# Two attention and mixture-of-experts layers, then a state-space and pooling block

A Trainium2 kernel in raw Bass, and a series of changes to it. Each change is traced through the code, then its result is given.

The kernel is written as five lanes, one per engine queue, each a list of instructions and semaphore waits that is played in order. Every counted instruction adds one to its engine's semaphore, `do` returns the running count as a mark, and `after=` turns marks into waits; each DMA adds 16 to a named semaphore. Most weights stream on the sync queue into six ring slots; all of these but `w_ada` are split by ACT and DVE into a high and a low part and enter PE as three matmuls per tile. `Rotation` hands out PSUM banks and SBUF tiles together with the marks of their last users. The last block moves data through DRAM scratch tensors to change layouts and reuses columns of one SBUF arena for many tensors.

## The inputs

The reference program's inputs, by name, type and shape:

~~~text
x: float32 [1, 512, 1024]
c: float32 [1, 1024]
w_ada: float32 [2, 1024, 6144]
b_ada: float32 [2, 6144]
norm_mix: float32 [2, 1024]
norm_ffn: float32 [2, 1024]
rel_bias: float32 [32, 48]
a_w_in: float32 [1, 1024, 9216]
a_w_out: float32 [1, 1024, 1024]
a_q_norm: float32 [1, 64]
a_k_norm: float32 [1, 64]
b_w_in: float32 [1, 1024, 3088]
b_f_bias: float32 [1, 16]
b_w_out: float32 [1, 1024, 1024]
b_q_norm: float32 [1, 64]
b_k_norm: float32 [1, 64]
router_group_w: float32 [2, 1024, 4]
router_group_b: float32 [2, 4]
router_expert_w: float32 [2, 1024, 16]
router_expert_b: float32 [2, 16]
w_gate: float32 [2, 16, 1024, 256]
w_up: float32 [2, 16, 1024, 256]
w_down: float32 [2, 16, 256, 1024]
norm_g_2: float32 [1, 1024]
w_in_2: float32 [1, 1024, 4096]
b_in_2: float32 [1, 4096]
ssm_log_dt_2: float32 [1, 32]
ssm_lam_re_2: float32 [1, 32, 64]
ssm_lam_im_2: float32 [1, 32, 64]
ssm_b_re_2: float32 [1, 32, 64, 16]
ssm_b_im_2: float32 [1, 32, 64, 16]
ssm_c_re_2: float32 [1, 32, 16, 64]
ssm_c_im_2: float32 [1, 32, 16, 64]
ssm_d_2: float32 [1, 512]
ssm_w_glu_2: float32 [1, 512, 512]
ssm_b_glu_2: float32 [1, 512]
pool_w_2: float32 [1, 4, 128, 128]
pool_scale_2: float32 [1, 512]
w_branch_a_2: float32 [1, 512, 1024]
w_branch_b_2: float32 [1, 512, 1024]
w_out_2: float32 [1, 1024, 1024]
final_norm_g_2: float32 [1024]
~~~

## The kernel

This version passes the check below. Parts that the changes do not touch are left out, as marked.

~~~python
from contextlib import ExitStack
import numpy as np
import concourse.bass as bass
from concourse import mybir
F32 = mybir.dt.float32
F32R = mybir.dt.float32r
ALU = mybir.AluOpType
ACT = mybir.ActivationFunctionType
AX = mybir.AxisListType.X
P = 128
SEQ = 512
D = 1024
KT = D // P
TB = SEQ // P
HD = 64
HEADS = D // HD
PAIRS = HEADS // 2
GROUPS = 3
DILATION = (1, 4, 16)
N_EXP = 16
EPG = 4
FF = D // 4
EPS = 1e-6
NEG = -1.0e30
UNIT = KT * P
SLOTS = 6
SPLITS = 3
ARENA = 23616
DIAG = (384, 256, 64)
DIAG_AT = (0, 384, 640)
SSM_W = 512
SG = 32
SC = 16
SP_ = 64
ST = SG * SP_ // P
CH = 8
NCH = SEQ // CH
ADA_AFTER = ((1, 1, 0), (2, 1, 1), (2, 1, 1))
POOL_WINDOWS = (2, 4, 8, 16)
COLS = {}
# ... lines 41 to 49 left out
N_COLS = _columns()
# ... lines 51 to 61 left out
        def expert(e):
            return [(f"w_{x}{layer}", 2 * e + n) for n in range(2) for x in ("gate", "up")]
# ... lines 64 to 78 left out
class Lane:
    def __init__(self, sem):
        self.sem, self.count, self.steps, self.reached = sem, 0, [], {}
    def wait(self, marks):
        for mark in marks:
# ... lines 84 to 86 left out
            if self.reached.get(sem.name, 0) < value:
                self.reached[sem.name] = value
                self.steps.append((None, (sem, value), {}, None))
    def do(self, instruction, *args, after=(), signal=True, **kw):
        self.wait(after)
        if not signal:
            self.steps.append((instruction, args, kw, None))
            return None
        self.count += 1
        self.steps.append((instruction, args, kw, (self.sem, 1)))
        return (self.sem, self.count)
    def last(self):
        return (self.sem, self.count) if self.count else None
# ... lines 100 to 108 left out
    def __init__(self, tiles):
        self.tiles, self.users, self.n = tiles, [[] for _ in tiles], -1
    def take(self):
        self.n += 1
        i = self.n % len(self.tiles)
        users, self.users[i] = self.users[i], []
        return i, self.tiles[i], users
    def used(self, i, *marks):
        self.users[i] += marks
def build(nc, a, out):
    ctx = ExitStack()
    with ctx:
        def sb(name, shape, dt=F32):
            return ctx.enter_context(nc.sbuf_tensor(name, shape, dt))
        def sem(name):
            return ctx.enter_context(nc.semaphore(name))
        bank = [ctx.enter_context(nc.psum_tensor(f"bank{i}", [P, 512], F32)) for i in range(8)]
        pe, act, dve, pool = (Lane(sem(f"{n}_done")) for n in ("pe", "act", "dve", "pool"))
        sp = Lane(sem("sp_unused"))
        V, S, T, G = nc.vector, nc.scalar, nc.tensor, nc.gpsimd
        dma_count = {}
        def dma(lane, engine, dst, src, s, after=()):
            lane.wait(after)
            dma_count[s.name] = dma_count.get(s.name, 0) + 16
            lane.steps.append((engine.dma_start, (dst, src), {}, (s, 16)))
            return (s, dma_count[s.name])
        def everything():
            return [lane.last() for lane in (pe, act, dve, pool)]
        def phase():
            marks = everything()
            for lane in (pe, act, dve, pool):
                lane.wait(marks)
# ... lines 141 to 174 left out
        def cut(at, shape):
            n = int(np.prod(shape))
            assert at + n <= ARENA, (at, n)
            names = "abcd"[:len(shape)]
            v = arena[:, at:at + n]
            if len(shape) > 1:
                v = v.rearrange(f"p ({' '.join(names)}) -> p {' '.join(names)}",
                                **{k: s for k, s in zip(names, shape)})
            return v
        def col(name, i=0, n=1):
            return cols[:, COLS[name][0] + i:COLS[name][0] + i + n]
        s_cols, s_const, s_x, s_bias, s_scratch, s_out = (sem(n) for n in (
            "columns_loaded", "constants_loaded", "x_loaded", "bias_rows", "scratch_moved", "out_stored"))
        cols_in = dma(sp, nc.sync, cols[:, :], a["cols"], s_cols)
        for dst, src in ((ident, "ident"), (halves, "halves"), (ones, "ones")):
            const_in = dma(pool, G, dst[:, :], a[src], s_const)
        x_in = dma(act, S, x[:, :, :], a["x"], s_x)
        slots = Rotation([ring[:, i, :] for i in range(SLOTS)])
        order = weight_order()
        loaded, splits = [], []
        high_free = [[] for _ in range(SPLITS)]
        def is_ada(n):
            return order[n][0].startswith("w_ada")
        def load_next():
            assert len(loaded) < SLOTS or len(loaded) - SLOTS in consumed
            name, unit = order[len(loaded)]
            i, tile, users = slots.take()
            loaded.append((i, tile, dma(sp, nc.sync, tile, a[name][unit], slot_sem[i], users)))
        consumed = set()
        split_n = [0, 0]
        def split_next():
            n = split_n[0]
            while n < len(order) and is_ada(n):
                splits.append(None)
                n += 1
            split_n[0] = n + 1
            if n >= len(order):
                return
            while len(loaded) <= n:
                load_next()
            i, tile, arrived = loaded[n]
            j = split_n[1] % SPLITS
            split_n[1] += 1
            high, low = w_high[:, j, :], w_low[:, j, :]
            m = act.do(S.activation, high, tile, ACT.Copy, after=[arrived, *high_free[j]])
            m = dve.do(V.tensor_tensor, low, tile, high.bitcast(F32), sub, after=[m, *high_free[j]])
            high_free[j] = []
            slots.used(i, m)
            consumed.add(n)
            splits.append((j, high, low, m))
        used_n = [0]
        def next_unit(name, unit):
            n = used_n[0]
            assert order[n] == (name, unit), (order[n], name, unit)
            used_n[0] += 1
            return n
        def matmuls(steps, after):
            pe.wait(after)
            for n, (o, w, m, start, stop) in enumerate(steps):
                mark = pe.do(T.matmul, o, w, m, start=start, stop=stop, signal=n == len(steps) - 1)
            return mark
        def transposes(steps, after):
            pe.wait(after)
            for n, (o, i) in enumerate(steps):
                mark = pe.do(T.transpose, o, i, ident[:i.shape[0], :i.shape[0]], signal=n == len(steps) - 1)
            return mark
        class Unit:
            def __init__(self, name, unit, ahead=2):
# ... lines 243 to 249 left out
                self.low = low.rearrange("p (k n) -> p k n", n=P)
            def times(self, o, moving, after=(), cols=range(KT), first=True, last=True, final=True):
                pe.wait([self.ready, *after])
                steps = []
                for n, k in enumerate(cols):
                    high, low, mark = moving(n)
                    pe.wait([mark])
                    for q, (w, m) in enumerate(((self.low, high), (self.high, low), (self.high, high))):
                        start = first and n == 0 and q == 0
                        stop = last and n == len(cols) - 1 and q == 2
                        end = n == len(cols) - 1 and q == 2
                        done = pe.do(T.matmul, o, w[:, k, :], m, start=start, stop=stop, signal=end)
                if final:
                    high_free[self.j] = [done]
                return done
        def linear(name, unit, moving, o, after):
            return Unit(name, unit).times(o, moving, after)
        def halve(value, high, low, after, dst_free=(), engine=None):
            m = act.do(S.activation, high, value, ACT.Copy, after=[*after, *dst_free])
            lane, e = engine or (dve, V)
            return lane.do(e.tensor_tensor, low, value, high.bitcast(F32), sub, after=[m, *dst_free])
        eps_set = dve.do(V.memset, eps[:, :], EPS)
        e1 = act.do(S.activation, ada_in[:, :], col("c", 0, KT), ACT.Exp, scale=-1.0, after=[cols_in])
        e2 = dve.do(V.tensor_scalar, ada_in[:, :], ada_in[:, :], 1.0, None, add, after=[e1, cols_in])
        e3 = dve.do(V.reciprocal, ada_in[:, :], ada_in[:, :], after=[e2])
        ada_ready = dve.do(V.tensor_tensor, ada_in[:, :], ada_in[:, :], col("c", 0, KT), mul, after=[e3])
        for i in range(4):
            gain_ready = dve.do(V.tensor_scalar, gain[:, i:i + 1], col("gains", i),
                                HD ** -0.5 if i % 2 == 0 else 1.0, None, mul)
        ada_prod = Rotation([cut(22016, [UNIT])])
        first_prod = Rotation([cut(UNIT * i, [UNIT]) for i in range(3)])
        ada_sum = Rotation([sb(f"ada_sum{i}", [P, P]) for i in range(2)])
        def ada_unit(layer, unit, banks, products=ada_prod, multiplier=(pool, G)):
            n = next_unit(f"w_ada{layer}", unit)
            while len(loaded) <= n:
# ... lines 285 to 297 left out
            si, part, su = ada_sum.take()
            m = dve.do(V.tensor_reduce, part[:, :], prod.rearrange("p (k n) -> p n k", n=P), AX, add,
                       after=[m, *su])
            products.used(pi, m)
            ada_pending.append((layer, unit, banks, si, part, m))
        ada_pending = []
        def ada_finish(keep=0):
            if len(ada_pending) <= keep:
                return None
            bi, b, users = ada_pending[0][2].take()
            todo, ada_pending[:] = ada_pending[:len(ada_pending) - keep], ada_pending[len(ada_pending) - keep:]
            for n, (layer, unit, banks, si, part, m) in enumerate(todo):
                done = matmuls([(b[:, n:n + 1], part[:, :], ones[:, 0:1], True, True)], [m, const_in, *users])
                ada_sum.used(si, done)
            for n, (layer, unit, banks, si, part, m) in enumerate(todo):
                mark = dve.do(V.tensor_tensor, mod[:, layer, unit:unit + 1], b[:, n:n + 1],
                              col("b_ada", 48 * layer + unit), add, after=[done])
            todo[0][2].used(bi, mark)
            return mark
        def inverse_root(width, summed):
            logged = act.do(S.activation, rs[:, :], bank[2][:, :], ACT.Ln, bias=eps[:, :],
                            scale=1.0 / width, after=[summed, eps_set, *rs_free])
            norm_free[:] = [logged]
            return act.do(S.activation, rs[:, :], rs[:, :], ACT.Exp, scale=-0.5, after=[logged])
        def ln_and_exp():
            act.do(S.preload_act_table_set, "natural_log_exp_and_others", signal=False)
        class Norm:
            def __init__(self):
                self.waiting, self.n = None, 0
            def feed(self, k, mark):
                i, tile, users = sq.take()
                squared = act.do(S.activation, tile[:, :], x[:, k, :], ACT.Square, after=[mark, *users])
                self.sum_up()
                self.waiting = (i, tile, squared)
            def sum_up(self):
                if self.waiting:
                    i, tile, squared = self.waiting
                    self.summed = matmuls([(bank[2][:, :], ones[:, :], tile[:, :], self.n == 0,
                                            self.n == KT - 1)], [squared, const_in, *norm_free])
                    sq.used(i, self.summed)
                    self.n += 1
                    self.waiting = None
            def scale(self):
                self.sum_up()
                assert self.n == KT
                rooted = act.do(S.activation, rs[:, :], bank[2][:, :], ACT.Sqrt, bias=eps[:, :],
                                scale=1.0 / D, after=[self.summed, eps_set, *rs_free])
                norm_free[:] = [rooted]
                return dve.do(V.reciprocal, rs[:, :], rs[:, :], after=[rooted])
            def apply(self, weight, shift, after, h_free=()):
                inverse = self.scale()
                while split_n[1] - sum(x is not None for x in splits[:used_n[0]]) < 2:
                    split_next()
                found = []
                for k in range(KT):
                    i, v, users = vals.take()
                    m = dve.do(V.scalar_tensor_tensor, v[:, :], x[:, k, :], weight(k), rs[:, :],
                               mul, mul, after=[inverse, *after, *users])
                    if shift is None:
                        m = halve(v[:, :], h_high[:, k, :], h_low[:, k, :], [m], h_free)
                    else:
                        m = act.do(S.activation, h_high[:, k, :], v[:, :], ACT.Identity, bias=shift(k),
                                   after=[m, *h_free])
                        m = dve.do(V.scalar_tensor_tensor, h_low[:, k, :], v[:, :], shift(k),
                                   h_high[:, k, :].bitcast(F32), add, sub, after=[m, *h_free])
                    vals.used(i, m)
                    found.append((h_high[:, k, :], h_low[:, k, :], m))
                rs_free[:] = [m]
                return found
        norm_free, rs_free = [], []
        def modulated(layer, half, norm, sums, after):
            sc = mod[:, layer, 24 * half + 8:24 * half + 16]
            m = dve.do(V.scalar_tensor_tensor, scale_in[:, :], sc, 1.0, col(norm, 8 * layer, 8),
                       add, mul, after=after)
            return sums.apply(lambda k: scale_in[:, k:k + 1],
                              lambda k: mod[:, layer, 24 * half + k:24 * half + k + 1], [m, *after])
        QK = [cut(at, [4, SEQ]) for at in (0, 2048)]
        prob = Rotation([cut(4096 + 512 * i, [SEQ]) for i in range(4)])
        probT = Rotation([cut(6144 + 512 * i, [SEQ]) for i in range(4)])
        raws = Rotation([cut(8192, [SEQ]), cut(23040, [SEQ])])
        mixed = cut(8704, [PAIRS, SEQ])
        bias2 = Rotation([cut(12800 + 1024 * i, [2, SEQ]) for i in range(2)])
        O = cut(14848, [2, GROUPS, SEQ])
# ... lines 381 to 385 left out
        def grouped(ap, g):
            if g == 0:
                return ap
            if g == 1:
                return ap.rearrange("p (n j) -> p j n", j=4)
            return ap.rearrange("p (n a j) -> p j a n", a=4, j=4)
# ... lines 392 to 398 left out
        class Projector:
            def __init__(self, layer, g, f, side, banks, h_in):
                self.layer, self.g, self.f, self.side = layer, g, f, side
                self.banks, self.h_in, self.ready, self.pending = banks, h_in, [], []
                self.unit = self.bank = None
# ... lines 404 to 440 left out
        def attention(layer, g, f, side, proj):
# ... lines 442 to 527 left out
            def values(c, hh):
# ... lines 529 to 538 left out
                if c == len(chunks) - 1 and hh == 1:
# ... lines 540 to 544 left out
                    o_done[g] = mark
            def widen(src):
                vi, v, vu = vals.take()
                wide = dve.do(V.tensor_copy, v[:, :].rearrange("p (t h n) -> p t h n", t=TB, h=2),
                              src[:, g, 2 * f:2 * f + 2, :].rearrange("p h t -> p t h").unsqueeze(3)
                              .broadcast_to([P, TB, 2, HD]), after=[stats_done[0], *vu])
                return vi, v, wide
            def spread(widened, dst):
                vi, v, wide = widened
                i, b, users = tr_banks.take()
                done = matmuls([(b[:, P * t:P * t + P], v[:, P * t:P * t + P], ident[:, :], True, True)
                                for t in range(TB)], [wide, *users])
                vals.used(vi, done)
                if dst is None:
                    return i, b, done
                m = act.do(S.activation, grouped(dst, g), straight(b[:, :], g), ACT.Copy,
                           after=[done, *rows_free])
                tr_banks.used(i, m)
                return m
            widened = []
            def widen_all():
                widened.extend(widen(src) for src in ((stat_m, stat_d) if layer == 0 else (stat_d,)))
            def rows():
                if layer == 0:
                    row_marks.append(spread(widened[0], m_rows[:, g, :]))
                    row_marks.append(spread(widened[1], d_rows[:, g, :]))
                    return
                i, b, done = spread(widened[0], None)
                vi, inverse, vu = vals.take()
                m = dve.do(V.reciprocal, inverse[:, :], b[:, :], after=[done, *vu])
                tr_banks.used(i, m)
                m = dve.do(V.tensor_tensor, mixed[:, f, :], mixed[:, f, :], inverse[:, :], mul,
                           after=[m, o_done[0]])
                vals.used(vi, m)
                mixed_done.append(m)
# ... lines 580 to 584 left out
                def step(*args, after=()):
                    return dve.do(V.tensor_tensor, *args, after=[dve.last(), *after])
# ... lines 587 to 590 left out
                def exponentials():
                    for j in range(GROUPS):
                        e = act.do(S.activation, m_rows[:, j, :], m_rows[:, j, :], ACT.Exp, after=[m])
                    deferred.append(lambda: combine(e))
# ... lines 595 to 630 left out
        cq_ready, head_rows = [None], {}
        def attend(layer, todo, h_in, extra):
            ln_and_exp()
            stages = []
            for n, (g, f) in enumerate([*todo, (None, None)]):
                if g is None:
                    mixed_in = []
                    ada_finish()
                    def mixed_halves(pairs):
                        for k in pairs:
                            m = halve(mixed[:, k, :], h_high[:, k, :], h_low[:, k, :],
                                      [mixed_done[k], projected])
                            mixed_in.append((h_high[:, k, :], h_low[:, k, :], m))
                    started = []
                    def start_unit(n, part):
                        if part == 0:
                            started.append((Unit(f"w_out{layer}", n, 2 - n), *proj_banks.take()))
# ... lines 648 to 682 left out
                stages = attention(layer, g, f, n % 2, proj)
        def project_out(name, x_gate, src, banks, started=()):
            sums = Norm()
            for n in range(KT):
                if n < len(started):
                    unit, i, b, users = started[n]
                    done = unit.times(b[:, :], lambda k: src(KT - 1), [], [KT - 1], first=False)
                else:
                    i, b, users = banks.take()
                    done = linear(name, n, src, b[:, :], users)
                if x_gate is None:
                    m = dve.do(V.tensor_tensor, x[:, n, :], x[:, n, :], b[:, :], add, after=[done])
                else:
                    m = dve.do(V.scalar_tensor_tensor, x[:, n, :], b[:, :], x_gate(n), x[:, n, :], mul,
                               add, after=[done])
                if n >= len(started):
                    banks.used(i, m)
                sums.feed(n, m)
            return sums
# ... lines 702 to 713 left out
        def load_bias(f):
            def diagonals(at, rows, width):
                return bass.AP(flat, at + 2 * f * 704, [[1, rows], [704, 2], [1, width]])
            ti, tile, after = bias2.take()
            dma(act, S, tile[:, :, 0:256], diagonals(DIAG_AT[0], P, 256), s_table, [stored, cleared, *after])
            m = dma(act, S, tile[:, :, 256:384], diagonals(DIAG_AT[1], P, P), s_table)
            for q in range(4):
                m = dma(act, S, tile[32 * q:32 * q + 32, :, 480 - 32 * q:512 - 32 * q],
                        diagonals(DIAG_AT[2], 32, 32), s_table)
            pair_bias[f] = (ti, tile, m)
        s_table = sem("bias_tile_loaded")
        sums = Norm()
        for n in range(16):
            ada_unit(0, n, proj_banks, first_prod, (pool, G) if n % 3 == 0 else (dve, V))
            if n >= KT:
                sums.feed(n - KT, x_in)
            mod_ready = ada_finish(0 if n == 15 else 1) or None
        for g in range(GROUPS):
            w = slice(DIAG_AT[g], DIAG_AT[g] + DIAG[g])
            done = matmuls([(bank[3 + g][0:16, 0:DIAG[g]], rel[:, 16 * g:16 * g + 16], onehot[:, w],
                             True, True)], [bias_in])
            diag_done = dve.do(V.tensor_tensor, diag[:, w], bank[3 + g][0:16, 0:DIAG[g]], masked[:, w],
                               add, after=[done, bias_in])
        stored = dma(pool, G, diag_dram, diag, s_bias, [diag_done])
        load_bias(0)
        h_in = modulated(0, 0, "norm_mix", sums, [mod_ready])
        ada_left = [(0, n) for n in range(16, 48)] + [(1, n) for n in range(48)]
        def more_ada(n, c):
            ada_finish()
            for _ in range(min(ADA_AFTER[n % GROUPS][c], len(ada_left))):
                ada_unit(*ada_left.pop(0), proj_banks)
        src, started = attend(0, [(g, f) for f in range(PAIRS) for g in range(GROUPS)], h_in, more_ada)
        attended = everything()
        sums = project_out("w_out0", lambda n: mod[:, 0, 16 + n:17 + n], src, Rotation(but01), started)
        w_router_high = sb("w_router_high", [P, KT, 20], F32R)
        w_router_low = sb("w_router_low", [P, KT, 20], F32R)
        moe_done = []
        def moe(layer, sums, beside=lambda turn_, banks: None):
            at = 0
            router_w = cut(at, [KT, 20])
# ... lines 754 to 783 left out
            def b3(v, n=4):
                return v.unsqueeze(2).broadcast_to([P, TB, n])
            def d(fn, *args, after=(), **kw):
                return dve.do(fn, *args, after=[dve.last(), *after], **kw)
# ... lines 788 to 827 left out
            def gate_rows():
                done = transposes([(bank[3][0:16, P * t:P * t + P], gates[:, t, :]) for t in range(TB)],
                                  [gates_ready[0]])
                rows[0] = act.do(S.activation, gate_t, bank[3][0:16, :], ACT.Copy, after=[done])
# ... lines 832 to 966 left out
        def c(fn, *args, after=(), **kw):
            return dve.do(fn, *args, after=[dve.last(), *after], **kw)
# ... lines 969 to 975 left out
        def over_c(v):
            return v.unsqueeze(2).broadcast_to([P, ST, SC])
# ... lines 978 to 985 left out
        MAGIC = 1.5 * 2.0 ** 23
# ... lines 987 to 990 left out
        PI = float(np.nextafter(np.float32(np.pi), np.float32(0)))
# ... lines 992 to 1000 left out
        def sine():
            m = reduced_angle(0.0, 0.0)
            ssm["sin"] = act.do(S.activation, par["sin"], par["r"], ACT.Sin, after=[m])
        def cosine():
            dve.wait([ssm["sin"]])
            m = reduced_angle(0.25, np.pi / 2)
            ssm["cos"] = act.do(S.activation, par["cos"], par["r"], ACT.Sin, after=[m])
# ... lines 1008 to 1024 left out
        def power(n):
            cmul(pw_re[:, n, :], pw_im[:, n, :], pw_re[:, n - 1, :], pw_im[:, n - 1, :],
                 par["are"], par["aim"], par["t1"], par["t2"])
        def input_weights():
            dve.wait([ssm["in"]])
            cmul(bb_re, bb_im, over_c(par["cre"]), over_c(par["cim"]), bre_t, bim_t, t16a, t16b)
        squared = [(par["cos"], par["sin"])]
        def square(n):
            dst = (par["are"], par["aim"]) if n % 2 == 0 else (par["cre"], par["cim"])
            cmul(*dst, *squared[-1], *squared[-1], par["t1"], par["t2"])
            squared.append(dst)
            c(V.tensor_tensor, par["mag8"], *([par["mag8" if n else "mag"]] * 2), mul)
# ... lines 1037 to 1045 left out
        def delayed_inputs(n):
            ssm["ba"] = cmul(ba_re[:, :, CH - 1 - n, :], ba_im[:, :, CH - 1 - n, :],
                             over_c(pw_re[:, n, :]), over_c(pw_im[:, n, :]), bb_re, bb_im, t16a, t16b)
# ... lines 1049 to 1092 left out
        ya = cut(8528, [4, SEQ])
        ga, gb = placed(10816, (8, SEQ), (8, SEQ))
        toep = cut(15424, [SG, P])
        bt = toep.rearrange("p (r s) n -> p r s n", r=2)
        bt_re, bt_im = bt[:, 0], bt[:, 1]
        pool_w = cut(19008, [4, P])
        w_re, w_im, s_re, s_im = placed(19520, *[(ST, NCH)] * 4)
        y_sb = cut(19520, [SG, NCH])
        ta, tc_ = placed(19520, *[(4, SEQ)] * 2)
        tb_ = cut(4432, [4, SEQ])
        ya_high, ya_low = (nc.alloc_sbuf_tensor_at(f"ya_{name}", [P, 4, SEQ], F32R, offset=arena_at + 4 * at)
                           for name, at in (("high", 0), ("low", 6480)))
        s_u, s_y, s_pool = sem("u_moved"), sem("y_moved"), sem("pool_loaded")
        h_in = sums.apply(lambda k: col("norm_g", k), None, [])
        banks2 = Rotation([bank[i] for i in (0, 1, 3, 4)])
        banks2.users = [list(moe_done) for _ in banks2.users]
        taps_stored = ssm["taps"]
        def project_in(n, dst, func, permuted=False, after=()):
            i, b, users = banks2.take()
            done = linear("w_in2", n, lambda k: h_in[k], b[:, :], users)
            src = b[:, :]
            if permuted:
                src = src.rearrange("p (c i) -> p i c", i=CH)
                dst = dst.rearrange("p (i c) -> p i c", i=CH)
            m = act.do(S.activation, dst, src, func, bias=col("b_in", n), after=[done, *after])
            banks2.used(i, m)
            return m
        r = Rotation([bank[i] for i in (5, 6, 7)])
        r.users = [list(moe_done) for _ in r.users]
        ua_in = []
        for n in range(4):
            ua_in.append(project_in(n, ua[:, n, :], ACT.Identity, True, [taps_stored]))
            src, dst = ((ba_re, bt_re), (ba_im, bt_im))[n // 2]
            for q in (8 * (n % 2), 8 * (n % 2) + 4):
                i, b, users = r.take()
                turned = transposes([(b[:, P * j:P * j + P],
                                      src[:, q + j, :, :].rearrange("p n c -> p (n c)"))
                                     for j in range(4)], [ssm["ba"], *users])
                m = act.do(S.activation, dst[:, q:q + 4, :].rearrange("p s n -> p (s n)"), b[:, :],
                           ACT.Copy, after=[turned])
                r.used(i, m)
        bt_in = m
        u_dram = a["u_scratch"]
        stored = dma(pool, G, u_dram, ua.rearrange("p t (i c) -> p t i c", i=CH), s_u, ua_in)
        view = u_dram.rearrange("(e c) t i n -> i c t e n", c=SC)
        for i in range(CH):
            for t in range(4):
                u_in = dma(pool, G, u_chunks[SC * i:SC * i + SC, 8 * t:8 * t + 8, :], view[i][:, t], s_u,
                           [stored, turned])
        c(V.memset, rot_re[:, :, 0], 1.0, after=[turned])
        c(V.memset, rot_im[:, :, 0], 0.0)
        n, step_ = 1, squared[-1]
        alt = [(par["cre"], par["cim"]), (par["nre"], par["den"])]
        za_in = []
        while n < NCH:
            bc = [v.unsqueeze(2).broadcast_to([P, ST, n]) for v in step_]
            cmul(rot_re[:, :, n:2 * n], rot_im[:, :, n:2 * n], rot_re[:, :, 0:n], rot_im[:, :, 0:n],
# ... lines 1150 to 1159 left out
        for dst, turned_b in ((w_re, bt_re), (w_im, bt_im)):
            for q in range(4):
# ... lines 1162 to 1170 left out
                r.used(bi, w_done)
        norm_free[:] = [w_done]
        toep_clear = pool.do(G.memset, toep, 0.0, after=[done])
        for i in range(CH):
            toep_in = dma(pool, G, toep[SC * i:SC * i + SC, :, SC * i:P],
                          tap_dram[:, :, 0:P - SC * i], s_taps, [taps_stored, toep_clear])
        pool_in = dma(pool, G, edge[:, :, :], a["edge"], s_pool)
        zb, zb_users, zb_in = [], [], []
        for rotation in (sq, sq, vals, vals):
            i, tile, users = rotation.take()
            zb.append(tile[:, :])
            zb_users.append((rotation, i, users))
        def gate_in(t):
            zb_in.append(project_in(12 + t, zb[t], ACT.Identity, after=zb_users[t][2]))
        c(V.tensor_tensor, tw1, w_re, rot_re, mul, after=[w_done])
        c(V.tensor_tensor, tw2, w_im, rot_im, mul)
# ... lines 1187 to 1201 left out
        L = NCH - 1
# ... lines 1203 to 1205 left out
        for half in range(2):
            for e in range(2):
                bi, b, users = r.take()
                steps = []
                for s_ in range(8):
# ... lines 1211 to 1213 left out
                    o = b[:, NCH * s_:NCH * s_ + NCH]
                    steps.append((o, toep[:, g, :], u_chunks[:, g, :], True, False))
                    steps.append((o, ca_re[rows, sx, 1:, :].rearrange("p n c -> p (n c)"),
                                  s_re[rows, sx, :], False, False))
                    steps.append((o, ca_im[rows, sx, 1:, :].rearrange("p n c -> p (n c)"),
                                  s_im[rows, sx, :], False, True))
                done = matmuls(steps, [s_done, toep_in, u_in, *users])
                y_out = act.do(S.activation, y_sb[:, 16 * half + e:16 * half + 16:2, :],
                               b[:, :].rearrange("p (s n) -> p s n", s=8), ACT.Copy, after=[done])
                r.used(bi, y_out)
        norm_free[:] = [y_out]
        y_dram = a["y_scratch"]
        stored = dma(pool, G, y_dram, y_sb, s_y, [y_out])
        yv = y_dram.rearrange("(i c) (t e) n -> t e c i n", c=SC, e=8)
        for t in range(4):
            for e in range(8):
                y_in = dma(pool, G, ya[SC * e:SC * e + SC, t, :].rearrange("p (i n) -> p i n", i=CH),
                           yv[t, e], s_y, [stored])
        pool_in = dma(pool, G, pool_w, a["pool_w"], s_pool, [done])
        ub_in = [project_in(8 + n, ub[:, n, :], ACT.Identity, after=[s_done]) for n in range(4)]
        def window_means(gi):
            win, cur, span, flip = POOL_WINDOWS[gi], ub[:, gi, :], 1, 0
            while span < win:
                dst = (win_a, win_b)[flip]
                c(V.tensor_tensor, dst[:, span:], cur[:, span:], cur[:, 0:SEQ - span], add,
                  after=[ub_in[gi], y_out])
                c(V.tensor_copy, dst[:, 0:span], cur[:, 0:span])
                cur, span, flip = dst, 2 * span, 1 - flip
            c(V.tensor_tensor, cur[:, 0:16], cur[:, 0:16], edge[:, gi, :], mul, after=[pool_in])
            return c(V.scalar_tensor_tensor, tc_[:, gi, :], cur, 1.0 / win, ub[:, gi, :], mul, sub)
        pooled = []
        for n in range(4):
            ga_in = project_in(16 + n, ga[:, n, :], ACT.Sigmoid)
            pooled.append(window_means(n))
        def gelu(t):
            c(V.scalar_tensor_tensor, ya[:, t, :], ua[:, t, :], col("ssm_d", t), ya[:, t, :], mul, add,
              after=[y_in])
            c(V.tensor_tensor, ta[:, t, :], ya[:, t, :], ya[:, t, :], mul)
            c(V.tensor_tensor, ta[:, t, :], ta[:, t, :], ya[:, t, :], mul)
            m = c(V.scalar_tensor_tensor, ta[:, t, :], ta[:, t, :], 0.044715, ya[:, t, :], mul, add)
            return act.do(S.activation, ta[:, t, :], ta[:, t, :], ACT.Tanh,
                          scale=float(np.sqrt(2 / np.pi)), after=[m])
        def gelu_end(t, m):
            c(V.tensor_scalar, ta[:, t, :], ta[:, t, :], 1.0, 0.5, add, mul, after=[m])
            m = c(V.tensor_tensor, ya[:, t, :], ta[:, t, :], ya[:, t, :], mul)
            return (ya_high[:, t, :], ya_low[:, t, :],
                    halve(ya[:, t, :], ya_high[:, t, :], ya_low[:, t, :], [m, pooled[-1]]))
        ya_in, tanh_done = [], None
        for n in range(4):
            ga_in = project_in(20 + n, ga[:, 4 + n, :], ACT.Sigmoid)
            if n:
                ya_in.append(gelu_end(n - 1, tanh_done))
            tanh_done = gelu(n)
        gb_in = project_in(24, gb[:, 0, :], ACT.Sigmoid)
        ya_in.append(gelu_end(3, tanh_done))
        gb_in = project_in(25, gb[:, 1, :], ACT.Sigmoid)
        glu = []
        for u in range(2):
            unit = Unit("w_glu", u)
            for j in range(2):
                i, b, users = banks2.take()
                done = unit.times(b[:, :], lambda k: ya_in[k], users, range(4 * j, 4 * j + 4),
                                  final=j == 1)
                m = act.do(S.activation, ta[:, 2 * u + j, :], b[:, :], ACT.Sigmoid,
                           bias=col("b_glu", 2 * u + j), after=[done])
                banks2.used(i, m)
                glu.append(m)
        glu_read = done
        def mixed_pool(gi):
            i, b, users = banks2.take()
            done = matmuls([(b[:, :], pool_w[:, gi, :], tc_[:, gi, :], True, True)],
                           [pooled[gi], pool_in, *users])
            m = act.do(S.activation, tc_[:, gi, :], b[:, :], ACT.Copy, scale=col("pool_scale", gi),
                       after=[done])
            banks2.used(i, m)
            m2 = act.do(S.activation, tb_[:, gi, :], zb[gi], ACT.Sigmoid, after=[pooled[-1], zb_in[gi]])
            c(V.tensor_tensor, tb_[:, gi, :], tb_[:, gi, :], zb[gi], mul, after=[m, m2])
            m = c(V.tensor_tensor, tc_[:, gi, :], tc_[:, gi, :], tb_[:, gi, :], mul)
            rotation, i, _ = zb_users[gi]
            rotation.used(i, m)
            return m
        def gated_y(t):
            m = act.do(S.activation, tb_[:, t, :], za[:, t, :], ACT.Sigmoid, after=[yb_ready[t]])
            c(V.tensor_tensor, tb_[:, t, :], tb_[:, t, :], za[:, t, :], mul, after=[m])
            c(V.tensor_tensor, tb_[:, t, :], tb_[:, t, :], ta[:, t, :], mul, after=glu)
            return c(V.tensor_tensor, ua[:, t, :].rearrange("p (n i) -> p i n", i=CH),
                     ya[:, t, :].rearrange("p (i n) -> p i n", i=CH),
                     tb_[:, t, :].rearrange("p (i n) -> p i n", i=CH), mul, after=[glu_read])
        yb_ready, ya_ready = [], []
        for n in range(2, 8):
            gb_in = project_in(24 + n, gb[:, n, :], ACT.Sigmoid)
            if n < 6:
                yb_ready.append(mixed_pool(n - 2))
            if n > 3:
                ya_ready.append(gated_y(n - 4))
        projected = pe.last()
        ya_in = [(h_high[:, t, :], h_low[:, t, :],
                  halve(ua[:, t, :], h_high[:, t, :], h_low[:, t, :], [ya_ready[t], projected]))
                 for t in range(4)]
        yb_in = [(h_high[:, 4 + t, :], h_low[:, 4 + t, :],
                  halve(tc_[:, t, :], h_high[:, 4 + t, :], h_low[:, 4 + t, :], [yb_ready[t], projected]))
                 for t in range(4)]
        merged = []
        for u in range(4):
            done_u = {}
            for name, src, gate in (("w_branch_a", ya_in, ga), ("w_branch_b", yb_in, gb)):
                unit = Unit(name, u)
                for j in range(2):
# ... lines 1322 to 1325 left out
                    m = dve.do(V.tensor_tensor, gate[:, n, :], gate[:, n, :], b[:, :], mul,
                               after=[done, gb_in])
                    banks2.used(i, m)
                    done_u[name, j] = m
            for j in range(2):
                n = 2 * u + j
                m = pool.do(G.tensor_tensor, ga[:, n, :], ga[:, n, :], gb[:, n, :], add,
                            after=[done_u["w_branch_a", j], done_u["w_branch_b", j]])
                m = halve(ga[:, n, :], merged_high[:, n, :], merged_low[:, n, :], [m])
                merged.append((merged_high[:, n, :], merged_low[:, n, :], m))
        banks3 = Rotation(but2)
        banks3.users = [[done_u["w_branch_b", 1], glu[-1], y_out] for _ in banks3.users]
        sums = project_out("w_out2", None, lambda k: merged[k], banks3)
        inverse = sums.scale()
        for k in range(KT):
            m = dve.do(V.scalar_tensor_tensor, x[:, k, :], x[:, k, :], col("final_g", k), rs[:, :],
                       mul, mul, after=[inverse])
            stored = dma(act, S, out[:, k, :], x[:, k, :], s_out, [m])
        act.wait([stored, x_in])
        block = ctx.enter_context(nc.Block())
        @block.sync
        def _(engine):
            sp.play(engine)
        @block.tensor
        def _(engine):
            pe.play(engine)
        @block.scalar
        def _(engine):
            act.play(engine)
        @block.vector
        def _(engine):
            dve.play(engine)
        @block.gpsimd
        def _(engine):
            pool.play(engine)
def bucket_rows():
    onehot = np.zeros((32, 704), np.float32)
    masked = np.zeros((16, 704), np.float32)
    for g, r in enumerate(DILATION):
        for j in range(DIAG[g]):
            dist = j - (31 if g == 2 else 127)
            if 0 <= dist <= P:
                d = dist * r
                if d < 16:
                    b = d
                else:
                    b = 16 + int(np.float32(np.log(np.float32(d) / np.float32(16)))
                                 / np.float32(np.log(2048 / 16)) * np.float32(16))
                onehot[min(b, 31), DIAG_AT[g] + j] = 1
            else:
                masked[:, DIAG_AT[g] + j] = NEG
    return onehot, masked
def units(w, k=KT):
    n = w.shape[1] // P
    return np.ascontiguousarray(w.reshape(k, P, n, P).transpose(2, 1, 0, 3)).reshape(n, P, k * P)
def half_units(w):
    n = w.shape[1] // (2 * P)
    return np.ascontiguousarray(w.reshape(4, P, n, 2, P).transpose(2, 1, 3, 0, 4)).reshape(n, P, UNIT)
def columns(v):
    return np.ascontiguousarray(v.reshape(-1, P).T)
def kernel(**inputs):
# ... lines 1387 to 1393 left out
    def gains(name):
        return np.concatenate([i[name][0], i[name][0]]).reshape(P, 1)
# ... lines 1396 to 1403 left out
        "pool_scale": columns(i["pool_scale_2"]), "final_g": columns(i["final_norm_g_2"]),
    }
    arr["cols"] = np.concatenate([packed[name] for name in COLS], axis=1)
    same = np.arange(P) // HD
    arr["ident"] = np.eye(P, dtype=np.float32)
    arr["halves"] = (same[:, None] == same[None, :]).astype(np.float32)
    arr["ones"] = np.ones((P, P), np.float32)
    arr["onehot"], arr["masked"] = bucket_rows()
    arr["rel_bias"] = i["rel_bias"]
    arr["first"] = np.tile(np.array([4, 3, 2, 1], np.float32), (P, 1))
    edge = np.ones((P, 4, 16), np.float32)
    for n, win in enumerate(POOL_WINDOWS):
        for t in range(16):
            edge[:, n, t] = win / min(t + 1, win)
    arr["edge"] = edge
    for layer in range(2):
        arr[f"w_ada{layer}"] = units(i["w_ada"][layer])
        wg, wu = i["w_gate"][layer], i["w_up"][layer]
        arr[f"w_gate{layer}"] = np.concatenate([units(wg[e]) for e in range(N_EXP)])
# ... lines 1423 to 1428 left out
        arr[f"b_router{layer}"] = np.tile(br, (P, 1))
# ... lines 1430 to 1448 left out
    for name, v in arr.items():
        fed[f"in_{name}"] = v
        aps[name] = nc.dram_tensor(f"in_{name}", v.shape, F32, kind="ExternalInput").ap()
    for name, shape in (("diag_scratch", [16, 704]), ("tap_scratch", [SC, SG, P]),
                        ("u_scratch", [P, 4, CH, NCH]), ("y_scratch", [P, SG, NCH])):
        aps[name] = nc.dram_tensor(name, shape, F32, kind="Internal").ap()
    out = nc.dram_tensor("out", [P, KT, SEQ], F32, kind="ExternalOutput").ap()
# ... lines 1456 to 1460 left out
~~~

## The check

Each version is built for the chip and then run in the instruction-level simulator with its race detector on. The run must end, and the outputs must be finite and agree with the reference within bounds. A version can fail by a data race (a PSUM bank conflict among them), a semaphore race, a deadlock, NaN or inf, wrong values, a read of memory that it has not written, or a refusal by the build. The simulator fills memory that was never written with NaN and refuses most reads of bytes that still belong to an earlier tile.

## Change 1, to the kernel above

~~~diff
--- before.py
+++ after.py
@@ -1102,7 +1102,7 @@
         tb_ = cut(4432, [4, SEQ])
         ya_high, ya_low = (nc.alloc_sbuf_tensor_at(f"ya_{name}", [P, 4, SEQ], F32R, offset=arena_at + 4 * at)
                            for name, at in (("high", 0), ("low", 6480)))
-        s_u, s_y, s_pool = sem("u_moved"), sem("y_moved"), sem("pool_loaded")
+        s_u, s_y, s_edge, s_pool = (sem(n) for n in ("u_moved", "y_moved", "edge_loaded", "pool_loaded"))
         h_in = sums.apply(lambda k: col("norm_g", k), None, [])
         banks2 = Rotation([bank[i] for i in (0, 1, 3, 4)])
         banks2.users = [list(moe_done) for _ in banks2.users]
@@ -1174,7 +1174,7 @@
         for i in range(CH):
             toep_in = dma(pool, G, toep[SC * i:SC * i + SC, :, SC * i:P],
                           tap_dram[:, :, 0:P - SC * i], s_taps, [taps_stored, toep_clear])
-        pool_in = dma(pool, G, edge[:, :, :], a["edge"], s_pool)
+        edge_in = dma(pool, G, edge[:, :, :], a["edge"], s_edge)
         zb, zb_users, zb_in = [], [], []
         for rotation in (sq, sq, vals, vals):
             i, tile, users = rotation.take()
@@ -1260,12 +1260,12 @@
                     halve(ya[:, t, :], ya_high[:, t, :], ya_low[:, t, :], [m, pooled[-1]]))
         ya_in, tanh_done = [], None
         for n in range(4):
-            ga_in = project_in(20 + n, ga[:, 4 + n, :], ACT.Sigmoid)
             if n:
                 ya_in.append(gelu_end(n - 1, tanh_done))
+            ga_in = project_in(20 + n, ga[:, 4 + n, :], ACT.Sigmoid)
             tanh_done = gelu(n)
+        ya_in.append(gelu_end(3, tanh_done))
         gb_in = project_in(24, gb[:, 0, :], ACT.Sigmoid)
-        ya_in.append(gelu_end(3, tanh_done))
         gb_in = project_in(25, gb[:, 1, :], ACT.Sigmoid)
         glu = []
         for u in range(2):
~~~

The change loads `edge` on its own semaphore `s_edge`, keeps the wait on `pool_in` in `window_means`, and issues each `gelu_end` ahead of the neighbouring `project_in`. Two things are to be checked: whether the read of `edge` in `window_means` is ordered after the DMA that fills it, and whether the earlier writes to `ya_high` and `ya_low` still follow every access to the bytes they share.

`window_means` looks up `pool_in` when it runs, and by then `pool_in = dma(pool, G, pool_w, a["pool_w"], s_pool, [done])` has bound it. That load is now alone on `s_pool`, so DVE waits for 16. The `edge` load went out earlier on the same gpsimd queue. The Trainium skill's page "DMA: Bandwidth & Descriptors" says that all 16 engines post a +1 for a gpsimd DMA, that a ring is consumed in order, and that the +1 lands only after every earlier write of its engine. Sixteen increments for `pool_w` therefore prove `edge` as well.

`halve` in `gelu_end` still waits on `m` and `pooled[-1]`, DVE counts that include all four `window_means`. `gelu_end(0)` still stands behind `project_in(20)`, whose Sigmoid waits on a PE mark later than the `y_sb` matmuls. The projections it now precedes write `ga` and `gb`, from arena column 10816 up; `ya_high` covers 0 to 2047 and `ya_low` 6480 to 8527. Their input `h_in` is needed by `project_in(25)` after those writes in either order, so the reordering exposes no shared byte.

Verdict: it passes the check.

Result: the version passed the check.

## Change 2, on top of change 1

~~~diff
--- before.py
+++ after.py
@@ -1133,11 +1133,11 @@
                 r.used(i, m)
         bt_in = m
         u_dram = a["u_scratch"]
-        stored = dma(pool, G, u_dram, ua.rearrange("p t (i c) -> p t i c", i=CH), s_u, ua_in)
+        stored = dma(act, S, u_dram, ua.rearrange("p t (i c) -> p t i c", i=CH), s_u, ua_in)
         view = u_dram.rearrange("(e c) t i n -> i c t e n", c=SC)
         for i in range(CH):
             for t in range(4):
-                u_in = dma(pool, G, u_chunks[SC * i:SC * i + SC, 8 * t:8 * t + 8, :], view[i][:, t], s_u,
+                u_in = dma(sp, nc.sync, u_chunks[SC * i:SC * i + SC, 8 * t:8 * t + 8, :], view[i][:, t], s_u,
                            [stored, turned])
         c(V.memset, rot_re[:, :, 0], 1.0, after=[turned])
         c(V.memset, rot_im[:, :, 0], 0.0)
@@ -1223,11 +1223,11 @@
                 r.used(bi, y_out)
         norm_free[:] = [y_out]
         y_dram = a["y_scratch"]
-        stored = dma(pool, G, y_dram, y_sb, s_y, [y_out])
+        stored = dma(act, S, y_dram, y_sb, s_y, [y_out])
         yv = y_dram.rearrange("(i c) (t e) n -> t e c i n", c=SC, e=8)
         for t in range(4):
             for e in range(8):
-                y_in = dma(pool, G, ya[SC * e:SC * e + SC, t, :].rearrange("p (i n) -> p i n", i=CH),
+                y_in = dma(sp, nc.sync, ya[SC * e:SC * e + SC, t, :].rearrange("p (i n) -> p i n", i=CH),
                            yv[t, e], s_y, [stored])
         pool_in = dma(pool, G, pool_w, a["pool_w"], s_pool, [done])
         ub_in = [project_in(8 + n, ub[:, n, :], ACT.Identity, after=[s_done]) for n in range(4)]
@@ -1239,7 +1239,7 @@
                   after=[ub_in[gi], y_out])
                 c(V.tensor_copy, dst[:, 0:span], cur[:, 0:span])
                 cur, span, flip = dst, 2 * span, 1 - flip
-            c(V.tensor_tensor, cur[:, 0:16], cur[:, 0:16], edge[:, gi, :], mul, after=[pool_in])
+            c(V.tensor_tensor, cur[:, 0:16], cur[:, 0:16], edge[:, gi, :], mul, after=[edge_in])
             return c(V.scalar_tensor_tensor, tc_[:, gi, :], cur, 1.0 / win, ub[:, gi, :], mul, sub)
         pooled = []
         for n in range(4):
@@ -1301,11 +1301,11 @@
                      tb_[:, t, :].rearrange("p (i n) -> p i n", i=CH), mul, after=[glu_read])
         yb_ready, ya_ready = [], []
         for n in range(2, 8):
-            gb_in = project_in(24 + n, gb[:, n, :], ACT.Sigmoid)
             if n < 6:
                 yb_ready.append(mixed_pool(n - 2))
             if n > 3:
                 ya_ready.append(gated_y(n - 4))
+            gb_in = project_in(24 + n, gb[:, n, :], ACT.Sigmoid)
         projected = pe.last()
         ya_in = [(h_high[:, t, :], h_low[:, t, :],
                   halve(ua[:, t, :], h_high[:, t, :], h_low[:, t, :], [ya_ready[t], projected]))
~~~

The change moves the `u_scratch` and `y_scratch` transfers to the scalar and sync queues, makes `window_means` wait on `edge_in`, and issues `project_in(24 + n)` after `mixed_pool` and `gated_y`. Two things are to be checked: whether the waits on `stored` in the sync queue can always be met, and whether the writes to `u_chunks` and `ya` remain ordered after earlier accesses without the gpsimd queue's order.

`do` and `dma` return a count only once the step is in its lane, so every wait names a step emitted earlier. ACT issues the `u_scratch` store after `ua_in`, and the weight loads those projections need stand ahead of the sync queue's wait on `stored`. The `y_scratch` store follows `y_out` in the same manner. No circle can form. Only the store can bring `s_u` or `s_y` to 16, since the 32 loads follow the wait; readers wait for 16 + 32 × 16 = 528.

The `u_chunks` loads wait on `turned` themselves. Ahead of those transposes PE waited on `h_in`, a DVE count that includes the reduces of the gpsimd `w_ada` products. The `ya` loads wait on a store behind `y_out`, hence on matmuls holding `[s_done, toep_in, u_in, *users]`. `toep_in` follows `toep_clear`, whose `pool_done` count includes every earlier counted gpsimd instruction. The gpsimd queue's order is not needed.

`edge_in` is the only count on `s_edge`, and `projected` is still the mark of `project_in(31)`.

Verdict: it passes the check.

Result: the version passed the check.

## Change 3, to the kernel above

~~~diff
--- before.py
+++ after.py
@@ -1105,7 +1105,6 @@
         s_u, s_y, s_pool = sem("u_moved"), sem("y_moved"), sem("pool_loaded")
         h_in = sums.apply(lambda k: col("norm_g", k), None, [])
         banks2 = Rotation([bank[i] for i in (0, 1, 3, 4)])
-        banks2.users = [list(moe_done) for _ in banks2.users]
         taps_stored = ssm["taps"]
         def project_in(n, dst, func, permuted=False, after=()):
             i, b, users = banks2.take()
@@ -1118,7 +1117,6 @@
             banks2.used(i, m)
             return m
         r = Rotation([bank[i] for i in (5, 6, 7)])
-        r.users = [list(moe_done) for _ in r.users]
         ua_in = []
         for n in range(4):
             ua_in.append(project_in(n, ua[:, n, :], ACT.Identity, True, [taps_stored]))
~~~

The change drops the `moe_done` marks with which the bank rotations `banks2` and `r` started. Two things are to be checked: whether the first `w_in2` matmuls into banks 0, 1, 3 and 4 are ordered after the last reads of those banks in `moe`, and whether the first transposes into banks 5, 6 and 7 are ordered after the last reads of those.

The dropped lines copied `moe_done` after `h_in = sums.apply(lambda k: col("norm_g", k), None, [])`, so the bank reads it marks were emitted before the first `w_in2` matmul. With `shift` None, `apply` ends each tile in `halve`: ACT's Copy into `h_high`, then DVE's subtraction, which waits on that Copy. Each mark is a running count. The mark of `h_in[0]` therefore needs every earlier counted DVE instruction, and through the Copy every earlier counted ACT instruction. In `times`, `pe.wait([mark])` for `h_in[0]` stands before the first matmul. Besides PE only ACT and DVE reach PSUM, so all reads of banks 0, 1, 3 and 4 in `moe` are over, whichever engine made them.

The first `r.take()` comes after `project_in(0, ...)` in the same trip of the loop. `linear` has by then put waits on all eight marks of `h_in` into PE's lane, and the transposes stand behind them in that lane. The ACT and DVE reads of banks 5, 6 and 7 are covered by the same two counts. Readers emitted from there on enter through `banks2.used(i, m)` and `r.used(i, m)`.

Verdict: it passes the check.

Result: the version passed the check.

## Change 4, on top of change 3

~~~diff
--- before.py
+++ after.py
@@ -1105,6 +1105,7 @@
         s_u, s_y, s_pool = sem("u_moved"), sem("y_moved"), sem("pool_loaded")
         h_in = sums.apply(lambda k: col("norm_g", k), None, [])
         banks2 = Rotation([bank[i] for i in (0, 1, 3, 4)])
+        banks2.users = [list(moe_done) for _ in banks2.users]
         taps_stored = ssm["taps"]
         def project_in(n, dst, func, permuted=False, after=()):
             i, b, users = banks2.take()
@@ -1331,9 +1332,7 @@
                             after=[done_u["w_branch_a", j], done_u["w_branch_b", j]])
                 m = halve(ga[:, n, :], merged_high[:, n, :], merged_low[:, n, :], [m])
                 merged.append((merged_high[:, n, :], merged_low[:, n, :], m))
-        banks3 = Rotation(but2)
-        banks3.users = [[done_u["w_branch_b", 1], glu[-1], y_out] for _ in banks3.users]
-        sums = project_out("w_out2", None, lambda k: merged[k], banks3)
+        sums = project_out("w_out2", None, lambda k: merged[k], Rotation(but2))
         inverse = sums.scale()
         for k in range(KT):
             m = dve.do(V.scalar_tensor_tensor, x[:, k, :], x[:, k, :], col("final_g", k), rs[:, :],
~~~

The change restores the `moe_done` marks on `banks2` and gives the last `project_out` a fresh `Rotation(but2)` without starting marks. Two things are to be checked: whether the waits on `merged` and on the `w_out2` weights order the first writes to each `but2` bank after its last read, and whether the first transposes through `r` are ordered after the bank reads in `moe`.

`banks2` turns over banks 0, 1, 3 and 4. The 32 `w_in2` projections, four `w_glu` tiles and four `mixed_pool` tiles take 40 banks, so each `u` of the branch loop starts at bank 0. Its last reader is DVE's product into `ga[:, 6, :]`, for `w_branch_a` at `u` = 3.

`but2`, by its name the banks other than the norm's bank 2, starts at bank 0, and a fresh `Rotation(but2)` returns no users. PE's first `w_out2` matmul waits on its unit's split, which `ahead=2` issues when `Unit("w_branch_a", 3)` is built, before that product, and on `merged[0]`, from `u` = 0. The `w_branch_b` matmuls in between wait on banks 3 and 4 as read at `u` = 2. None of these DVE counts reaches the product. `merged[6]` would, but only the seventh `k` waits on it. The Trainium skill's page "PSUM — Partial Sum Buffer" says that such a write and read of one bank are not arbitrated.

The first transposes through `r` stand behind `project_in(0)` in PE's lane, whose waits on `h_in` cover the earlier ACT and DVE bank reads.

Verdict: it fails with a data race.

Result: the version failed with a data race.

~~~text
PsumBankConflict: PSUM bank conflict (core 0): PE WRITE(bank0) and the earlier DVE READ(bank0) both use PSUM bank 0, partitions 0-31, and nothing orders them: the earlier instruction is DVE instruction #2373 and engine PE is only synchronized with DVE instructions through #2372. Two engines may not access one 2048-byte PSUM bank within the same 32-partition quadrant at the same time, reads included and whether or not their bytes overlap (here partitions 0-127 on DVE and 0-127 on PE): the bank is one single-ported RAM per partition and the hardware does not arbitrate. On trn2 the NEFF runs to completion and NRT reports TRAINIUM_NC_ERROR_TYPE_PSUM_COLLISION (NRT_EXEC_COMPLETED_WITH_ERR, code 1004), a colliding read can return corrupted data and a colliding Activation or DVE write is mostly dropped; measured for every pairing of a PE write, an Activation read or write and a DVE read or write in one block, clean across quadrants and across banks. Order the two with a semaphore wait, or put them on different banks. (neuron-cc's scheduler fences such pairs, in a pass concourse does not run; Tile serializes the accesses to each PSUM bank.)
[cut]
~~~

## Change 5, on top of change 2

~~~diff
--- before.py
+++ after.py
@@ -186,7 +186,7 @@
         s_cols, s_const, s_x, s_bias, s_scratch, s_out = (sem(n) for n in (
             "columns_loaded", "constants_loaded", "x_loaded", "bias_rows", "scratch_moved", "out_stored"))
         cols_in = dma(sp, nc.sync, cols[:, :], a["cols"], s_cols)
-        for dst, src in ((ident, "ident"), (halves, "halves"), (ones, "ones")):
+        for dst, src in ((ident, "ident"), (halves, "halves")):
             const_in = dma(pool, G, dst[:, :], a[src], s_const)
         x_in = dma(act, S, x[:, :, :], a["x"], s_x)
         slots = Rotation([ring[:, i, :] for i in range(SLOTS)])
@@ -200,6 +200,9 @@
             name, unit = order[len(loaded)]
             i, tile, users = slots.take()
             loaded.append((i, tile, dma(sp, nc.sync, tile, a[name][unit], slot_sem[i], users)))
+        def load_ahead():
+            while len(loaded) - SLOTS in consumed and len(loaded) < len(order):
+                load_next()
         consumed = set()
         split_n = [0, 0]
         def split_next():
@@ -269,6 +272,7 @@
             lane, e = engine or (dve, V)
             return lane.do(e.tensor_tensor, low, value, high.bitcast(F32), sub, after=[m, *dst_free])
         eps_set = dve.do(V.memset, eps[:, :], EPS)
+        ones_set = dve.do(V.memset, ones[:, :], 1.0)
         e1 = act.do(S.activation, ada_in[:, :], col("c", 0, KT), ACT.Exp, scale=-1.0, after=[cols_in])
         e2 = dve.do(V.tensor_scalar, ada_in[:, :], ada_in[:, :], 1.0, None, add, after=[e1, cols_in])
         e3 = dve.do(V.reciprocal, ada_in[:, :], ada_in[:, :], after=[e2])
@@ -307,7 +311,7 @@
             bi, b, users = ada_pending[0][2].take()
             todo, ada_pending[:] = ada_pending[:len(ada_pending) - keep], ada_pending[len(ada_pending) - keep:]
             for n, (layer, unit, banks, si, part, m) in enumerate(todo):
-                done = matmuls([(b[:, n:n + 1], part[:, :], ones[:, 0:1], True, True)], [m, const_in, *users])
+                done = matmuls([(b[:, n:n + 1], part[:, :], ones[:, 0:1], True, True)], [m, ones_set, *users])
                 ada_sum.used(si, done)
             for n, (layer, unit, banks, si, part, m) in enumerate(todo):
                 mark = dve.do(V.tensor_tensor, mod[:, layer, unit:unit + 1], b[:, n:n + 1],
@@ -333,26 +337,31 @@
                 if self.waiting:
                     i, tile, squared = self.waiting
                     self.summed = matmuls([(bank[2][:, :], ones[:, :], tile[:, :], self.n == 0,
-                                            self.n == KT - 1)], [squared, const_in, *norm_free])
+                                            self.n == KT - 1)], [squared, ones_set, *norm_free])
                     sq.used(i, self.summed)
                     self.n += 1
                     self.waiting = None
             def scale(self):
+                ln_and_exp()
                 self.sum_up()
                 assert self.n == KT
-                rooted = act.do(S.activation, rs[:, :], bank[2][:, :], ACT.Sqrt, bias=eps[:, :],
-                                scale=1.0 / D, after=[self.summed, eps_set, *rs_free])
-                norm_free[:] = [rooted]
-                return dve.do(V.reciprocal, rs[:, :], rs[:, :], after=[rooted])
+                return inverse_root(D, self.summed)
             def apply(self, weight, shift, after, h_free=()):
-                inverse = self.scale()
                 while split_n[1] - sum(x is not None for x in splits[:used_n[0]]) < 2:
                     split_next()
-                found = []
-                for k in range(KT):
+                inverse = self.scale()
+                found, scaled = [], []
+                def scale_tile(k):
                     i, v, users = vals.take()
                     m = dve.do(V.scalar_tensor_tensor, v[:, :], x[:, k, :], weight(k), rs[:, :],
                                mul, mul, after=[inverse, *after, *users])
+                    rs_free[:] = [m]
+                    scaled.append((i, v, m))
+                scale_tile(0)
+                for k in range(KT):
+                    if k + 1 < KT:
+                        scale_tile(k + 1)
+                    i, v, m = scaled[k]
                     if shift is None:
                         m = halve(v[:, :], h_high[:, k, :], h_low[:, k, :], [m], h_free)
                     else:
@@ -362,7 +371,6 @@
                                    h_high[:, k, :].bitcast(F32), add, sub, after=[m, *h_free])
                     vals.used(i, m)
                     found.append((h_high[:, k, :], h_low[:, k, :], m))
-                rs_free[:] = [m]
                 return found
         norm_free, rs_free = [], []
         def modulated(layer, half, norm, sums, after):
@@ -563,6 +571,9 @@
                 return m
             widened = []
             def widen_all():
+                if layer == 1:
+                    d = stat_d[:, g, 2 * f:2 * f + 2, :]
+                    stats_done[0] = dve.do(V.reciprocal, d, d, after=stats_done)
                 widened.extend(widen(src) for src in ((stat_m, stat_d) if layer == 0 else (stat_d,)))
             def rows():
                 if layer == 0:
@@ -735,8 +746,8 @@
             diag_done = dve.do(V.tensor_tensor, diag[:, w], bank[3 + g][0:16, 0:DIAG[g]], masked[:, w],
                                add, after=[done, bias_in])
         stored = dma(pool, G, diag_dram, diag, s_bias, [diag_done])
+        h_in = modulated(0, 0, "norm_mix", sums, [mod_ready])
         load_bias(0)
-        h_in = modulated(0, 0, "norm_mix", sums, [mod_ready])
         ada_left = [(0, n) for n in range(16, 48)] + [(1, n) for n in range(48)]
         def more_ada(n, c):
             ada_finish()
@@ -1135,6 +1146,7 @@
         u_dram = a["u_scratch"]
         stored = dma(act, S, u_dram, ua.rearrange("p t (i c) -> p t i c", i=CH), s_u, ua_in)
         view = u_dram.rearrange("(e c) t i n -> i c t e n", c=SC)
+        load_ahead()
         for i in range(CH):
             for t in range(4):
                 u_in = dma(sp, nc.sync, u_chunks[SC * i:SC * i + SC, 8 * t:8 * t + 8, :], view[i][:, t], s_u,
@@ -1225,6 +1237,7 @@
         y_dram = a["y_scratch"]
         stored = dma(act, S, y_dram, y_sb, s_y, [y_out])
         yv = y_dram.rearrange("(i c) (t e) n -> t e c i n", c=SC, e=8)
+        load_ahead()
         for t in range(4):
             for e in range(8):
                 y_in = dma(sp, nc.sync, ya[SC * e:SC * e + SC, t, :].rearrange("p (i n) -> p i n", i=CH),
@@ -1407,7 +1420,6 @@
     same = np.arange(P) // HD
     arr["ident"] = np.eye(P, dtype=np.float32)
     arr["halves"] = (same[:, None] == same[None, :]).astype(np.float32)
-    arr["ones"] = np.ones((P, P), np.float32)
     arr["onehot"], arr["masked"] = bucket_rows()
     arr["rel_bias"] = i["rel_bias"]
     arr["first"] = np.tile(np.array([4, 3, 2, 1], np.float32), (P, 1))
~~~

The change fills `ones` by memset, takes norm roots through `inverse_root`, runs `scale_tile` one tile ahead, adds `load_ahead`, moves `load_bias(0)`, and inverts `stat_d` in `widen_all` for layer 1. Two things are to be checked: whether layer 1's `rows` multiplies `mixed` by one over the original `stat_d`, and whether `scale_tile` writes each `vals` tile only after its previous readers finish.

For layer 1 `widen_all` now runs `V.reciprocal` in place on `stat_d[:, g, 2 * f:2 * f + 2, :]`, and `widen` waits on it through `stats_done[0]`. The widened copy therefore holds 1/d. `spread(widened[0], None)` multiplies it by `ident`, which turns the layout and keeps the values, so `b` holds 1/d too. `rows` still runs `dve.do(V.reciprocal, inverse[:, :], b[:, :], after=[done, *vu])`, which gives d back, and multiplies `mixed[:, f, :]` by it. An entry of 4 becomes 0.25 and then 4, so `mixed` is scaled by 4 where 1/4 is due, a factor of d squared. Every step is ordered; the arithmetic is wrong for all head pairs of layer 1.

`scale_tile(k + 1)` takes its tile before `vals.used(i, m)` of tile k. The `zb` loop holds two `vals` tiles at once, so there are at least two. The take for k + 2 comes a trip later, after that `used`, and its `users` carry `m`, a DVE mark that itself waited on ACT's read. This place holds, and the output is still wrong.

Verdict: it gives wrong values.

Result: the version gave wrong values.

~~~text
output 0 (1, 512, 1024): relative error 4.442e-01 (under 2e-2 is asked for); farthest at (0, 333, 86): -2.2190160751342773 for 1.9941202402114868
~~~

## Change 6, on top of change 2

~~~diff
--- before.py
+++ after.py
@@ -1102,7 +1102,7 @@
         tb_ = cut(4432, [4, SEQ])
         ya_high, ya_low = (nc.alloc_sbuf_tensor_at(f"ya_{name}", [P, 4, SEQ], F32R, offset=arena_at + 4 * at)
                            for name, at in (("high", 0), ("low", 6480)))
-        s_u, s_y, s_edge, s_pool = (sem(n) for n in ("u_moved", "y_moved", "edge_loaded", "pool_loaded"))
+        s_u, s_y, s_pool = sem("u_moved"), sem("y_moved"), sem("pool_loaded")
         h_in = sums.apply(lambda k: col("norm_g", k), None, [])
         banks2 = Rotation([bank[i] for i in (0, 1, 3, 4)])
         banks2.users = [list(moe_done) for _ in banks2.users]
@@ -1174,7 +1174,7 @@
         for i in range(CH):
             toep_in = dma(pool, G, toep[SC * i:SC * i + SC, :, SC * i:P],
                           tap_dram[:, :, 0:P - SC * i], s_taps, [taps_stored, toep_clear])
-        edge_in = dma(pool, G, edge[:, :, :], a["edge"], s_edge)
+        edge_in = dma(pool, G, edge[:, :, :], a["edge"], s_pool)
         zb, zb_users, zb_in = [], [], []
         for rotation in (sq, sq, vals, vals):
             i, tile, users = rotation.take()
~~~

The change removes `s_edge` and makes the `edge` load signal `s_pool`, the semaphore of the `pool_w` load, while `window_means` still waits on `edge_in`. Two things are to be checked: whether the value in `pool_in` proves that `pool_w` has landed before `mixed_pool` reads it, and whether reaching the value in `edge_in` proves that every byte of `edge` has landed.

`dma` counts per semaphore, so the `edge` load now gives `edge_in` = (`s_pool`, 16) and the `pool_w` load gives `pool_in` = (`s_pool`, 32). No other load signals `s_pool`. Thirty-two is the sum of every increment of both loads, so when the matmuls of `mixed_pool` pass their wait, `pool_w` is complete.

`window_means` waits for 16 only. The `pool_w` load is held by `[done]`, the mark of the last `toep` matmuls, and by no DVE read of `edge`. The first `window_means` also comes after those matmuls, through `y_out`, so the second load can be running before DVE reaches `after=[edge_in]`. A gpsimd load collects one increment from each of 16 engines, which finish independently of each other. If ten engines have posted for `edge` and six of them have posted for `pool_w` too, `s_pool` stands at 16 while six engines still owe their share of `edge`. The product with `edge[:, gi, :]` may then read bytes that have not arrived. The wait can be met by increments of either load, which is a race on the semaphore.

Verdict: it fails with a semaphore race.

Result: the version failed with a semaphore race.

~~~text
SemaphoreRace: DVE (I-19573) waits for semaphore $125 pool_loaded >= 16, which can be met by Pool (I-20742) (incremented it to 16) and also by Pool (I-20744) (incremented it to 32): on hardware the wait may pass after either.
~~~

## Change 7, on top of change 2

~~~diff
--- before.py
+++ after.py
@@ -200,6 +200,9 @@
             name, unit = order[len(loaded)]
             i, tile, users = slots.take()
             loaded.append((i, tile, dma(sp, nc.sync, tile, a[name][unit], slot_sem[i], users)))
+        def load_ahead():
+            while len(loaded) - SLOTS in consumed and len(loaded) < len(order):
+                load_next()
         consumed = set()
         split_n = [0, 0]
         def split_next():
@@ -1133,11 +1136,11 @@
                 r.used(i, m)
         bt_in = m
         u_dram = a["u_scratch"]
-        stored = dma(act, S, u_dram, ua.rearrange("p t (i c) -> p t i c", i=CH), s_u, ua_in)
+        stored = dma(pool, G, u_dram, ua.rearrange("p t (i c) -> p t i c", i=CH), s_u, ua_in)
         view = u_dram.rearrange("(e c) t i n -> i c t e n", c=SC)
         for i in range(CH):
             for t in range(4):
-                u_in = dma(sp, nc.sync, u_chunks[SC * i:SC * i + SC, 8 * t:8 * t + 8, :], view[i][:, t], s_u,
+                u_in = dma(pool, G, u_chunks[SC * i:SC * i + SC, 8 * t:8 * t + 8, :], view[i][:, t], s_u,
                            [stored, turned])
         c(V.memset, rot_re[:, :, 0], 1.0, after=[turned])
         c(V.memset, rot_im[:, :, 0], 0.0)
@@ -1225,6 +1228,7 @@
         y_dram = a["y_scratch"]
         stored = dma(act, S, y_dram, y_sb, s_y, [y_out])
         yv = y_dram.rearrange("(i c) (t e) n -> t e c i n", c=SC, e=8)
+        load_ahead()
         for t in range(4):
             for e in range(8):
                 y_in = dma(sp, nc.sync, ya[SC * e:SC * e + SC, t, :].rearrange("p (i n) -> p i n", i=CH),
~~~

The change returns the `u_scratch` store and the `u_chunks` loads to the gpsimd queue and calls a new `load_ahead` before the `ya` loads on the sync queue. Two things are to be checked: whether every weight load that `load_ahead` issues targets a slot whose readers are waited for and can finish, and whether the `u_chunks` loads stay ordered after `stored` and `turned`.

`load_ahead` calls `load_next` only while `len(loaded) - SLOTS in consumed`. Load number L goes into slot L mod 6, last held by unit L − 6. For the `w_in2` units in the ring here, `split_next` runs `slots.used(i, m)` before `consumed.add(n)`, so `slots.take()` returns `m` and the DMA waits on it. `m` is DVE's subtraction, which reads the tile and itself waits on ACT's Copy, the other reader. Both were emitted earlier, and their own waits name still earlier steps, so the sync queue cannot hang there. ACT's wait on `arrived` also precedes `m`, so the slot's semaphore has no second load in flight. The loop consumes nothing and so stops.

The `u_chunks` loads go through `dma(pool, G, ...)` with `[stored, turned]`, and the gpsimd lane places both waits ahead of the first load. `stored` is the first DMA on `s_u`, value 16, and the 32 loads follow the wait, so only the store can meet it. `turned` is PE's count after the last transposes of `ba_re` and `ba_im`. The matmuls that read `u_chunks` wait for 528, all 33 transfers.

Verdict: it passes the check.

Result: the version passed the check.
